# A change to a kernel

A Trainium2 kernel in Tile. Each change is traced through the code before it is run; then its result is given, and at the end why.

## The inputs

From the reference program:

~~~python
D_MODEL = 2048
BATCH = 1
SEQ = 256
DEPTH = 4
N_MIXERS = 4
N_SSD = (DEPTH + 3) // 4
N_FOX = (DEPTH + 2) // 4
N_MLA = (DEPTH + 1) // 4
N_S5 = DEPTH // 4
ALPHA = (2.0 * DEPTH) ** 0.25
BETA = (8.0 * DEPTH) ** -0.25
LN_EPS = 1e-5
RMS_EPS = 1e-6
Q_BLOCK = 128
SSD_EXPAND = 2
SSD_D_INNER = SSD_EXPAND * D_MODEL
SSD_HEADDIM = 64
SSD_HEADS = SSD_D_INNER // SSD_HEADDIM
SSD_GROUPS = 8
SSD_STATE = 128
SSD_CONV = 4
SSD_CHUNK = 128
SSD_CONV_DIM = SSD_D_INNER + 2 * SSD_GROUPS * SSD_STATE
SSD_IN_DIM = SSD_D_INNER + SSD_CONV_DIM + SSD_HEADS
DT_PROJ_SCALE = 0.1
FOX_HEADS = 16
FOX_HEAD_DIM = D_MODEL // FOX_HEADS
FOX_WIDTH = FOX_HEADS * FOX_HEAD_DIM
FOX_IN_DIM = 4 * FOX_WIDTH + FOX_HEADS
FGATE_PROJ_SCALE = 0.1
MLA_HEADS = 16
MLA_Q_RANK = 512
MLA_KV_RANK = 512
MLA_NOPE = 128
MLA_ROPE = 64
MLA_V = 128
MLA_WIDTH = MLA_HEADS * MLA_V
MLA_IN_DIM = MLA_Q_RANK + MLA_KV_RANK + MLA_ROPE + MLA_WIDTH
ROPE_BASE = 10000.0
S5_WIDTH = D_MODEL
S5_GROUP = 16
~~~

The reference program's inputs, by name, type and shape:

~~~text
x: float32 [1, 256, 2048]
positions: int32 [1, 256]
ln_g: float32 [4, 2048]
ln_b: float32 [4, 2048]
ssd_w_in: float32 [1, 2048, 10304]
ssd_conv_w: float32 [1, 4, 6144]
ssd_conv_b: float32 [1, 6144]
ssd_dt_bias: float32 [1, 64]
ssd_a_log: float32 [1, 64]
ssd_d: float32 [1, 64]
ssd_norm_w: float32 [1, 4096]
ssd_w_out: float32 [1, 4096, 2048]
fox_w_in: float32 [1, 2048, 8208]
fox_f_bias: float32 [1, 16]
fox_w_out: float32 [1, 2048, 2048]
mla_w_in: float32 [1, 2048, 3136]
mla_q_norm: float32 [1, 512]
mla_kv_norm: float32 [1, 512]
mla_w_q_up: float32 [1, 512, 3072]
mla_w_kv_up: float32 [1, 512, 4096]
mla_w_out: float32 [1, 2048, 2048]
s5_w_in: float32 [1, 2048, 4096]
s5_lambda_re: float32 [1, 128, 64]
s5_lambda_im: float32 [1, 128, 64]
s5_log_step: float32 [1, 128]
s5_b_re: float32 [1, 128, 64, 16]
s5_b_im: float32 [1, 128, 64, 16]
s5_c_re: float32 [1, 128, 16, 64]
s5_c_im: float32 [1, 128, 16, 64]
s5_d: float32 [1, 2048]
s5_w_glu: float32 [1, 2048, 2048]
s5_b_glu: float32 [1, 2048]
s5_w_out: float32 [1, 2048, 2048]
~~~

## The kernel

This version passes the check below. Parts that the changes do not touch are left out, as marked.

~~~python
import heapq
import math
from contextlib import ExitStack
import numpy as np
import concourse.bass as bass
import concourse.tile as tile
from concourse import mybir
from concourse.masks import make_identity
F32 = mybir.dt.float32
F32R = mybir.dt.float32r
I32 = mybir.dt.int32
AF = mybir.ActivationFunctionType
# ... lines 13 to 15 left out
P = 128
# ... lines 17 to 24 left out
class Core:
    def __init__(self, tc, ctx, A):
        self.tc, self.nc, self.A = tc, tc.nc, A
        nc = self.nc
        pool = lambda name, bufs=1, **kw: ctx.enter_context(tc.tile_pool(name=name, bufs=bufs, **kw))
# ... lines 30 to 34 left out
        self.dp = pool("dram", 1, space=bass.MemoryType.DRAM)
# ... lines 36 to 60 left out
    def store_res(self):
        self.res_d = self.dp.tile([T, D], F32, name="res_d")
# ... lines 63 to 68 left out
    def raw(self, shape, name):
        first = self.short_raw or self.nraw % 7 < 3
        self.nraw += 1
        return self.wp.tile(shape, F32, tag="raw" if first else "rawb", bufs=3 if first else 4, name=name)
    def half(self, src, i, n=2048):
# ... lines 74 to 78 left out
        hi = self.wp.tile([P, n // 2], F32R, tag="whi", bufs=4, name="whi")
        lo = self.wp.tile([P, n // 2], F32R, tag="wlo", bufs=4, name="wlo")
# ... lines 81 to 90 left out
    def acc(self, name="acc"):
        return self.ps.tile([P, 512], F32, tag="acc", bufs=4, name=name)
    def aux(self, name="aux"):
        return self.ps.tile([P, 512], F32, tag="aux", bufs=4, name=name)
    def proj_T_steps(self, src, hT, ps, m=P):
# ... lines 96 to 103 left out
    def proj_T(self, src, hT, ps, m=P):
        for _ in self.proj_T_steps(src, hT, ps, m):
            pass
    def proj_tok(self, srcs, aT, n=512, mid=None, before=None):
        ps = [self.acc("pt0"), self.acc("pt1")]
        N = 2 * len(srcs)
        h = 0
        hooked = bool(self.hooks)
        while h < N:
# ... lines 113 to 116 left out
            ws = [self.half(srcs[(h + i) // 2], (h + i) % 2, 4 * n) for i in range(m)]
# ... lines 118 to 134 left out
    def proj_Tk(self, srcs, aT, each=None):
        ps = [self.acc("pk0"), self.acc("pk1")]
        mm = self.nc.tensor.matmul
        n = len(srcs)
        for q, src in enumerate(srcs):
# ... lines 140 to 155 left out
    def rsqrt(self, v, n, tag):
# ... lines 157 to 160 left out
        for it in range(3):
            t = self.tp.tile([P, n], F32, tag=tag + "t", name="nt")
            y = self.tp.tile([P, n], F32, tag=tag + "y", name="ny", bufs=4)
# ... lines 164 to 168 left out
    def rsqrt_half(self, h, tag):
# ... lines 170 to 173 left out
        for it in range(3):
            t = self.tp.tile([P, 1], F32, tag=tag + "t", name="nt")
            y = self.tp.tile([P, 1], F32, tag=tag + "y", name="ny", bufs=4)
# ... lines 177 to 204 left out
        nc, A = self.nc, self.A
# ... lines 206 to 217 left out
    def out_layer(self, li, parts, out=None):
        nc = self.nc
        V = nc.vector
# ... lines 221 to 268 left out
        def load_gb(h):
# ... lines 270 to 273 left out
            t = self.wp.tile([P, 2, 512], F32, tag="rawb", bufs=4, name="gb")
# ... lines 275 to 318 left out
    def attend(self, logits, V, h, finish, shift=None):
# ... lines 320 to 354 left out
def ssd(C, hT, out):
    nc, A = C.nc, C.A
    mm, tr = nc.tensor.matmul, nc.tensor.transpose
    G, E, NH = 8, 8, 64
    with C.tc.tile_pool(name="ssd", bufs=1) as sp, C.tc.tile_pool(name="ssd_t", bufs=1) as tp:
        arena = C.cp.tile([P, 4096], F32, tag="hres", name="arena")
        small = {}
        for k, shape in (("cw", [P, 48, 4]), ("cb", [P, 48]), ("nw", [P, 32]), ("dtb", [NH, 1]), ("alog", [NH, 1])):
            small[k] = sp.tile(shape, F32, name=k)
        cw, cb, nw, dtb = (small[k] for k in ("cw", "cb", "nw", "dtb"))
        dsk = sp.tile([P, NH], F32, name="dsk")
        a = sp.tile([NH, 1], F32, name="a")
        upm = sp.tile([P, P], F32, name="upm")
# ... lines 368 to 379 left out
        yT = C.new_yT(sp, 32)
        acsT = sp.tile([NH, T], F32, name="acsT")
        tok = sp.tile([P, 6, NH], F32, name="tok")
        dt_t, acs_t, dte, eacs = [tok[:, c] for c in range(2)], [tok[:, 2 + c] for c in range(2)], tok[:, 4], tok[:, 5]
        def bc(x, g):
# ... lines 385 to 387 left out
        def conv(src, ti, pool_tag, bufs):
            ps = C.acc("cps")
            C.proj_T(src, hT, ps[:, 0:T])
            c = tp.tile([P, T], F32, tag="conv", name="conv", bufs=2)
# ... lines 392 to 394 left out
            r = tp.tile([P, T], F32, tag=pool_tag, name=pool_tag, bufs=bufs)
# ... lines 396 to 398 left out
        def decays():
# ... lines 400 to 409 left out
            for c in range(2):
                cs = slice(c * P, (c + 1) * P)
# ... lines 412 to 422 left out
        def decay(g):
            rows = tp.tile([P, 512], F32, tag="rows", name="rows", bufs=1)
# ... lines 425 to 433 left out
        def group(g):
# ... lines 435 to 445 left out
            def scores():
                cbp = C.aux("cbp")
                for c in range(2):
                    cs = slice(c * P, (c + 1) * P)
# ... lines 450 to 464 left out
            def inputs():
# ... lines 466 to 468 left out
                for c in range(2):
                    nc.scalar.copy(xs[:, c], xp[c])
                    nc.vector.tensor_tensor(heads(xdt[:, c]), heads(xp[c]), bc(dt_t[c], g), op=ALU.mult)
                nc.gpsimd.tensor_tensor(heads(xdd), heads(xdt[:, 0]), bc(dte, g), op=ALU.mult)
                for c in range(2):
                    nc.gpsimd.tensor_tensor(heads(xs[:, c]), heads(xs[:, c]), bc(dsk, g), op=ALU.mult)
# ... lines 475 to 495 left out
            def across():
# ... lines 497 to 499 left out
                nc.vector.tensor_tensor(heads(off), heads(ops), bc(eacs, g), op=ALU.mult)
# ... lines 501 to 508 left out
                if g == G - 1:
# ... lines 510 to 526 left out
        for g in range(G):
            group(g)
        return C.out_layer(0, lambda cb, **kw: C.proj_tok([A["ssd_o"][cb, q] for q in range(8)], yT, **kw), out)
def fox(C, hT, out):
    nc, A = C.nc, C.A
    H = 16
    with C.tc.tile_pool(name="fox", bufs=1) as fp, C.tc.tile_pool(name="fox_t", bufs=2) as tp, C.tc.tile_pool(name="s5p", bufs=1) as pp:
        C.lt = tp
        mask = C.causal(fp)
        V = [fp.tile([P, 2, 512], F32, tag=f"V{g}", name=f"V{g}") for g in range(4)]
        def v_strip(cb):
            ps = C.proj_tok([A["fox_v"][cb, q] for q in range(4)], hT)
            for t in range(2):
                nc.scalar.copy(V[cb][:, t], ps[t])
        v_strip(0)
        fb = fp.tile([H, 1], F32, name="fb")
        nc.sync.dma_start(fb, A["fox_fb"])
        fps = C.acc("fps")
        C.proj_T(A["fox_f"], hT, fps[0:H, 0:T], m=H)
        x, lf, one = V[2][0:H, 0, 0:T], V[2][0:H, 0, T:], V[2][0:H, 1, 0:T]
        nc.vector.tensor_scalar(x, fps[0:H, 0:T], fb, None, op0=ALU.add)
        l1 = C.softplus_neg_abs(x, T, H, V[3].rearrange("p a b -> p (a b)"))
        nc.vector.scalar_tensor_tensor(lf, x, 0.0, l1, op0=ALU.min, op1=ALU.subtract)
        nc.vector.memset(one, 1.0)
        cum = fp.tile([H, T], F32, name="cum")
        nc.vector.tensor_tensor_scan(cum, one, lf, 0.0, op0=ALU.mult, op1=ALU.add)
        cq = fp.tile([P, H, 2], F32, name="cq")
        def turn_cum():
            cps = C.aux("cps")
            for t in range(2):
                nc.tensor.transpose(cps[:, t * H:(t + 1) * H], cum[:, t * P:(t + 1) * P], C.ident[0:H, 0:H])
            nc.vector.tensor_copy(cq, cps[:, 0:2 * H].rearrange("p (t h) -> p h t", t=2))
        C.defer(3, turn_cum)
        for cb in range(1, 4):
            v_strip(cb)
        yT = ([None] * H, [None] * H)
        steps = s5_params(C, pp)
        next(steps)
        sc = P ** -0.5
        def head(h):
            row = tp.tile([1, T], F32, tag="row", name="row")
            nc.gpsimd.dma_start(row, cum[h:h + 1, :])
            ck = tp.tile([P, 2, P], F32, tag="ck", name="ck")
            nc.gpsimd.partition_broadcast(ck.rearrange("p a b -> p (a b)"), row)
            ckm = tp.tile([P, 2, P], F32, tag="ckm", name="ckm")
            nc.gpsimd.tensor_tensor(ckm, ck, mask, op=ALU.add)
            next(steps)
            qk = []
            for nm in ("fox_q", "fox_k"):
                ps = C.acc(nm)
                C.proj_T(A[nm][h], hT, ps[:, 0:T])
                s = tp.tile([P, T], F32, tag=nm, name=nm)
                nc.scalar.copy(s, ps[:, 0:T])
                qk.append(s)
            q, k = qk
            def logits():
                lps = C.aux("lps")
                mm = nc.tensor.matmul
                mm(lps[:, 0:128], q[:, 0:128], k[:, 0:128], start=True, stop=True)
                mm(lps[:, 128:256], q[:, 128:256], k[:, 128:256], start=True, stop=True)
                mm(lps[:, 256:384], q[:, 128:256], k[:, 0:128], start=True, stop=True)
                lg = tp.tile([P, 384], F32, tag="lg", name="lg")
                nc.vector.scalar_tensor_tensor(lg[:, 0:256], lps[:, 0:256], sc, ckm.rearrange("p a b -> p (a b)"),
                                               op0=ALU.mult, op1=ALU.subtract)
                nc.vector.scalar_tensor_tensor(lg[:, 256:384], lps[:, 256:384], sc, ck[:, 0, :], op0=ALU.mult, op1=ALU.subtract)
                return lg
            def finish(o):
                if h % 4 == 0:
                    g = h // 4
                    for i, tag in enumerate((f"V{g - 1}" if g else "y0h", f"y{g}l")):
                        t = fp.tile([P, 4, T], F32R, tag=tag, name=f"y{g}{i}")
                        yT[i][h:h + 4] = [t[:, n] for n in range(4)]
                y = tp.tile([P, T], F32, tag="yf", name="yf")
                nc.vector.scalar_tensor_tensor(y, o[:, 0:T], 0.5, th, op0=ALU.mult, op1=ALU.mult)
                C.split(yT[0][h], yT[1][h], y)
            C.defer(1, C.attend(logits, lambda: V[h // 4], h % 4, finish, shift=cq[:, h, :]))
            zps = C.acc("zps")
            C.proj_T(A["fox_z"][h], hT, zps[:, 0:T])
            th = tp.tile([P, T], F32, tag="th", name="th")
            nc.scalar.activation(th, zps[:, 0:T], AF.Tanh, scale=0.5)
# ... lines 607 to 612 stand in the diff
PI_B = round((TWO_PI - PI_A) * 2.0 ** 21) / 2.0 ** 21
PI_C = float(np.float32(TWO_PI - PI_A - PI_B))
ROUND = 1.5 * 2.0 ** 23
PI_MAX = 3.1415925
def reduce_angle(nc, r, k, ang):
    nc.vector.tensor_scalar(k, ang, 1.0 / TWO_PI, ROUND, op0=ALU.mult, op1=ALU.add)
    nc.vector.tensor_scalar(k, k, ROUND, None, op0=ALU.subtract)
    nc.vector.scalar_tensor_tensor(r, k, -PI_A, ang, op0=ALU.mult, op1=ALU.add)
    nc.vector.scalar_tensor_tensor(r, k, -PI_B, r, op0=ALU.mult, op1=ALU.add)
    nc.vector.scalar_tensor_tensor(r, k, -PI_C, r, op0=ALU.mult, op1=ALU.add)
    nc.vector.tensor_scalar(r, r, PI_MAX, -PI_MAX, op0=ALU.min, op1=ALU.max)
def mla(C, hT, out):
    nc, A = C.nc, C.A
    H, R, NR = 16, 64, 512
    mm = nc.tensor.matmul
    with C.tc.tile_pool(name="mla", bufs=1) as mp, C.tc.tile_pool(name="mla_t", bufs=2) as tp:
        C.lt = tp
        mask = C.causal(mp)
        pos_i = mp.tile([P, 2], I32, name="pos_i")
        nc.sync.dma_start(pos_i, A["pos"])
        frq = mp.tile([P, 32], F32, name="frq")
        nc.sync.dma_start(frq, A["inv_freq"])
        qn = mp.tile([P, 2, 4], F32, name="qn")
        nc.sync.dma_start(qn, A["mla_nT"])
        pos = mp.tile([P, 2], F32, name="pos")
        nc.vector.tensor_copy(pos, pos_i)
        ang = mp.tile([P, 2, 32], F32, name="ang")
        for t in range(2):
            nc.vector.tensor_scalar(ang[:, t], frq, pos[:, t:t + 1], None, op0=ALU.mult)
        red = mp.tile([P, 2, 32], F32, name="red")
        kk = mp.tile([P, 2, 32], F32, name="kk")
        reduce_angle(nc, red, kk, ang)
        sin = mp.tile([P, 2, 32], F32, name="sin")
        cos = mp.tile([P, 2, 32], F32, name="cos")
        nc.scalar.activation(sin, red, AF.Sin)
        half_pi = mp.tile([P, 1], F32, name="half_pi")
        nc.vector.memset(half_pi, math.pi / 2)
        nc.scalar.activation(kk, red, AF.Abs)
        nc.scalar.activation(cos, kk, AF.Sin, bias=half_pi, scale=-1.0)
        def rope(dst, src, t, n):
            c = cos[:, t, None, :].to_broadcast([P, n, 32])
            s = sin[:, t, None, :].to_broadcast([P, n, 32])
            u = tp.tile([P, 8, 32], F32, tag="ru", name="ru")[:, 0:n]
            v = tp.tile([P, 8, 32], F32, tag="rv", name="rv")[:, 0:n]
            nc.vector.tensor_tensor(u, src[:, :, 0:32], c, op=ALU.mult)
            nc.vector.tensor_tensor(v, src[:, :, 32:64], s, op=ALU.mult)
            nc.vector.tensor_tensor(dst[:, :, 0:32], u, v, op=ALU.subtract)
            u = tp.tile([P, 8, 32], F32, tag="ru", name="ru")[:, 0:n]
            v = tp.tile([P, 8, 32], F32, tag="rv", name="rv")[:, 0:n]
            nc.vector.tensor_tensor(u, src[:, :, 0:32], s, op=ALU.mult)
            nc.vector.tensor_tensor(v, src[:, :, 32:64], c, op=ALU.mult)
            nc.vector.tensor_tensor(dst[:, :, 32:64], u, v, op=ALU.add)
        lat = mp.tile([P, 2, 2 * NR + R], F32, tag="lat", name="lat")
        c0 = 0
        for si, n in enumerate(LAT_STRIPS):
            ps = C.proj_tok([A[f"mla_lat{si}"][q] for q in range(4)], hT, n=n)
            for t in range(2):
                nc.scalar.copy(lat[:, t, c0:c0 + n], ps[t][:, 0:n])
            c0 += n
        sq = mp.tile([P, 4], F32, name="sq")
        for t in range(2):
            for l in range(2):
                junk = tp.tile([P, NR], F32, tag="qr", name="junk")
                nc.scalar.activation(junk, lat[:, t, l * NR:(l + 1) * NR], AF.Square, accum_out=sq[:, 2 * t + l:2 * t + l + 1])
        ms = mp.tile([P, 4], F32, name="ms")
        nc.vector.tensor_scalar(ms, sq, 1.0 / NR, RMS_EPS, op0=ALU.mult, op1=ALU.add)
        rs = C.rsqrt(ms, 4, "rms")
        for t in range(2):
            for l in range(2):
                x = lat[:, t, l * NR:(l + 1) * NR]
                nc.vector.tensor_scalar(x, x, rs[:, 2 * t + l:2 * t + l + 1], None, op0=ALU.mult)
        latT = []
        for l in range(2):
            hi = [mp.tile([P, T], F32R, name=f"lh{l}{k}") for k in range(4)]
            lo = [mp.tile([P, T], F32R, name=f"ll{l}{k}") for k in range(4)]
            for half in range(2):
                pt = C.aux("latp")
                for j in range(2):
                    for t in range(2):
                        k0 = l * NR + (2 * half + j) * P
                        nc.tensor.transpose(pt[:, j * T + t * P:j * T + (t + 1) * P], lat[:, t, k0:k0 + P], C.ident)
                for j in range(2):
                    kb = 2 * half + j
                    src, w = pt[:, j * T:(j + 1) * T], qn[:, l, kb:kb + 1]
                    nc.scalar.activation(hi[kb], src, AF.Copy, scale=w)
                    nc.vector.scalar_tensor_tensor(lo[kb], src, w, hi[kb], op0=ALU.mult, op1=ALU.subtract)
            latT.append((hi, lo))
        kr = mp.tile([P, 2, 2, R], F32, name="kr")
        kpe = mp.tile([P, T], F32, name="kpe")
        kps = C.aux("kps")
        for t in range(2):
            rope(kr[:, t, 0:1], lat[:, t, None, 2 * NR:], t, 1)
            nc.vector.tensor_copy(kr[:, t, 1], kr[:, t, 0])
            nc.tensor.transpose(kps[:, t * P:(t + 1) * P], kr[:, t].rearrange("p a b -> p (a b)"), C.ident)
        nc.scalar.copy(kpe, kps[:, 0:T])
        zs = [mp.tile([P, T], F32, name=f"zs{h}") for h in range(H)]
        for h in range(H):
            zps = C.acc("zps")
            C.proj_T(A["mla_z"][h], hT, zps[:, 0:T])
            th = tp.tile([P, T], F32, tag="th", name="th")
            nc.scalar.activation(th, zps[:, 0:T], AF.Tanh, scale=0.5)
            nc.vector.scalar_tensor_tensor(zs[h], th, 1.0, zps[:, 0:T], op0=ALU.add, op1=ALU.mult)
        qpe = mp.tile([P, 8, T], F32, tag="lat", name="qpe")
        for s in range(2):
            ps = C.proj_tok([A["mla_qr"][s, 0]], latT[0])
            for t in range(2):
                qr = tp.tile([P, 8, R], F32, tag="qr", name="qr")
                rope(qr, ps[t].rearrange("p (a b) -> p a b", a=8), t, 8)
                pt = C.aux("qrp")
                for k in range(4):
                    nc.tensor.transpose(pt[:, k * P:(k + 1) * P], qr[:, 2 * k:2 * k + 2].rearrange("p a b -> p (a b)"), C.ident)
                nc.scalar.copy(qpe[:, 4 * s:4 * s + 4, t * P:(t + 1) * P], pt.rearrange("p (k b) -> p k b", k=4))
        yT = C.new_hT()
        sc = (P + R) ** -0.5
        def head(h, q, k, V):
            b = 64 * (h % 2)
            qr, kr_ = qpe[b:b + 64, h // 2], kpe[b:b + 64]
            def logits():
                lps = C.aux("lps")
                for d, qt, kt in ((0, 0, 0), (1, 1, 1), (2, 1, 0)):
                    o, a, e = lps[:, d * P:(d + 1) * P], slice(qt * P, (qt + 1) * P), slice(kt * P, (kt + 1) * P)
                    mm(o, q[:, a], k[:, e], start=True, stop=False)
                    mm(o, qr[:, a], kr_[:, e], start=False, stop=True)
                lg = tp.tile([P, 384], F32, tag="lg", name="lg")
                nc.vector.scalar_tensor_tensor(lg[:, 0:256], lps[:, 0:256], sc, mask.rearrange("p a b -> p (a b)"),
                                               op0=ALU.mult, op1=ALU.subtract)
                nc.vector.tensor_scalar(lg[:, 256:384], lps[:, 256:384], sc, None, op0=ALU.mult)
                return lg
            def finish(o):
                y = tp.tile([P, T], F32, tag="yf", name="yf")
                nc.vector.scalar_tensor_tensor(y, o[:, 0:T], 0.5, zs[h], op0=ALU.mult, op1=ALU.mult)
                C.split(yT[0][h], yT[1][h], y)
            return C.attend(logits, lambda: V[0], h % 4, finish)
        for g in range(4):
            qs, ks, Vs = [], [], []
            for nm, l, dst in (("mla_qn", 0, qs), ("mla_kn", 1, ks)):
                for c, ps in enumerate(C.proj_Tk([A[nm][g, 0]], latT[l])):
                    s = tp.tile([P, T], F32, tag=nm, name=nm, bufs=5)
                    nc.scalar.copy(s, ps)
                    dst.append(s)
            for c in range(4):
                C.defer(1 + c, head(4 * g + c, qs[c], ks[c], Vs))
            V = tp.tile([P, 2, 512], F32, tag="Vg", name="Vg")
            Vs.append(V)
            for t, ps in enumerate(C.proj_tok([A["mla_v"][g, 0]], latT[1])):
                nc.scalar.copy(V[:, t], ps)
        return C.out_layer(2, lambda cb, **kw: C.proj_tok([A["mla_o"][cb, q] for q in range(4)], yT, **kw), out)
LN2_HI = 0.693359375
LN2_LO = math.log(2.0) - LN2_HI
def s5_params(C, sp):
    nc, A = C.nc, C.A
    V, G = nc.vector, nc.gpsimd
# ... lines 765 to 772 stand in the diff
    qr, qi = sp.tile([P, NJ], F32, name="qr"), sp.tile([P, NJ], F32, name="qi")
    lre, lim, ls = (C.s5_in[:, i] for i in range(3))
    s2k, ki = ki, ki.bitcast(I32)
    def expm1(x):
        V.tensor_scalar(x, x, -88.1, 88.8, op0=ALU.max, op1=ALU.min)
        V.tensor_scalar(k, x, 1.0 / math.log(2.0), ROUND, op0=M, op1=Ad)
        V.tensor_scalar(k, k, ROUND, None, op0=Sb)
        V.scalar_tensor_tensor(r, k, -LN2_HI, x, op0=M, op1=Ad)
        V.scalar_tensor_tensor(r, k, -LN2_LO, r, op0=M, op1=Ad)
        V.tensor_scalar(pm, r, 1.0 / 5040, None, op0=M)
        for f in (720, 120, 24, 6, 2, 1):
            V.scalar_tensor_tensor(pm, pm, 1.0 / f, r, op0=Ad, op1=M)
        V.tensor_scalar(ki, k, 127.0, 2.0 ** 23, op0=Ad, op1=M)
    expm1(ls)
    step = ls
    V.scalar_tensor_tensor(step, pm, 1.0, s2k, op0=Ad, op1=M)
    V.tensor_tensor(ar, lre, step, op=M)
    V.tensor_tensor(ai, lim, step, op=M)
    expm1(ar)
    V.tensor_tensor(e1, pm, s2k, op=M)
    V.tensor_tensor(er, e1, s2k, op=Ad)
    V.scalar_tensor_tensor(e1, s2k, -1.0, e1, op0=Ad, op1=Ad)
    reduce_angle(nc, r, k, ai)
    h, h2 = ar, ai
    V.tensor_scalar(h, r, 0.5, None, op0=M)
    V.tensor_tensor(h2, h, h, op=M)
    V.tensor_scalar(sn, h2, 1.0 / math.factorial(13), None, op0=M)
    for n in (11, 9, 7, 5, 3):
        V.scalar_tensor_tensor(sn, sn, (-1.0) ** (n // 2) / math.factorial(n), h2, op0=Ad, op1=M)
    V.scalar_tensor_tensor(sn, sn, 1.0, h, op0=Ad, op1=M)
    V.tensor_scalar(cs, h2, -1.0 / math.factorial(14), None, op0=M)
    for n in (12, 10, 8, 6, 4, 2):
        V.scalar_tensor_tensor(cs, cs, (-1.0) ** (n // 2) / math.factorial(n), h2, op0=Ad, op1=M)
    cm = h
    V.scalar_tensor_tensor(cm, sn, -2.0, sn, op0=M, op1=M)
    V.scalar_tensor_tensor(sn, cs, 1.0, sn, op0=Ad, op1=M)
    V.tensor_scalar(sn, sn, 2.0, None, op0=M)
    pw = sp.tile([P, 5, 2, NJ], F32, name="pw")
    V.memset(pw[:, 0, 0], 1.0)
    V.memset(pw[:, 0, 1], 0.0)
    br, bi = pw[:, 1, 0], pw[:, 1, 1]
    V.scalar_tensor_tensor(br, cm, 1.0, er, op0=Ad, op1=M)
    V.scalar_tensor_tensor(bi, sn, -1.0, er, op0=M, op1=M)
    V.scalar_tensor_tensor(u, cm, 1.0, e1, op0=Ad, op1=M)
    V.tensor_tensor(u, u, cm, op=Ad)
    V.tensor_tensor(qr, lre, lre, op=M)
    V.tensor_tensor(qi, lim, lim, op=M)
    V.tensor_tensor(qr, qr, qi, op=Ad)
    V.reciprocal(cs, qr)
    w = e1
    V.tensor_tensor(qr, u, lre, op=M)
    V.scalar_tensor_tensor(w, bi, -1.0, lim, op0=M, op1=M)
    V.tensor_tensor(qr, qr, w, op=Ad)
    V.tensor_tensor(qr, qr, cs, op=M)
    V.scalar_tensor_tensor(qi, bi, -1.0, lre, op0=M, op1=M)
    V.tensor_tensor(w, u, lim, op=M)
    V.tensor_tensor(qi, qi, w, op=Sb)
    V.tensor_tensor(qi, qi, cs, op=M)
    for n in range(2, 5):
        a, b = pw[:, n - 1, 0], pw[:, n - 1, 1]
        G.tensor_tensor(u, a, br, op=M)
        G.tensor_tensor(w, b, bi, op=M)
        G.tensor_tensor(pw[:, n, 0], u, w, op=Sb)
        G.tensor_tensor(u, a, bi, op=M)
        G.tensor_tensor(w, b, br, op=M)
        G.tensor_tensor(pw[:, n, 1], u, w, op=Ad)
    for n in range(4):
        at = sp.tile([P, 2, 2, NJ], F32, tag="pn", name="at", bufs=2)
        for c in range(2):
            G.tensor_copy(at[:, 0, c], pw[:, 4, 0] if n == 0 else qa[0])
        if n == 0:
            qa, qb = (u, pm), (k, r)
            G.tensor_copy(qa[0], pw[:, 4, 0])
            G.tensor_copy(qa[1], pw[:, 4, 1])
        G.tensor_copy(at[:, 1, 0], qa[1])
        G.tensor_scalar(at[:, 1, 1], qa[1], -1.0, 0.0, op0=M, op1=Ad)
        G.dma_start(C.A_d[:, n], at)
        if n < 3:
            G.tensor_tensor(qb[0], qa[0], pw[:, 4, 0], op=M)
            G.tensor_tensor(w, qa[1], pw[:, 4, 1], op=M)
            G.tensor_tensor(qb[0], qb[0], w, op=Sb)
            G.tensor_tensor(qb[1], qa[0], pw[:, 4, 1], op=M)
# ... lines 855 to 874 stand in the diff
        t0 = sp.tile([P, 4, 5, 16], F32, tag="t0", name="t0")
        t1 = sp.tile([P, 4, 5, 16], F32, tag="t1", name="t1")
        G.tensor_tensor(t0[:, :, 0], bre, q(qr), op=M)
        G.tensor_tensor(t1[:, :, 0], bim, q(qi), op=M)
        G.tensor_tensor(bb[:, 0], t0[:, :, 0], t1[:, :, 0], op=Sb)
        G.tensor_tensor(t0[:, :, 0], bre, q(qi), op=M)
        G.tensor_tensor(t1[:, :, 0], bim, q(qr), op=M)
        G.tensor_tensor(bb[:, 1], t0[:, :, 0], t1[:, :, 0], op=Ad)
        d = bd[n % 2]
        for b in range(2):
            rows = slice(64 * b, 64 * b + 64)
            G.tensor_copy(d[rows, :, :, 16 * b:16 * b + 16], bb[rows].rearrange("p c j i -> p j c i"))
        def outer(dst, re, im, nk, rev):
            pk = pw[:, 0:4][:, ::-1] if rev else pw
            L = lambda c: pk[:, :, c, js].rearrange("p k j -> p j k")[:, :, :, None].to_broadcast([P, 4, nk, 16])
            X = lambda x: x[:, :, None, :].to_broadcast([P, 4, nk, 16])
            a, b = t0[:, :, 0:nk], t1[:, :, 0:nk]
            G.tensor_tensor(a, L(0), X(re), op=M)
            G.tensor_tensor(b, L(1), X(im), op=M)
            G.tensor_tensor(dst[:, 0], a, b, op=Ad)
            a, b = t0[:, :, 0:nk], t1[:, :, 0:nk]
            G.tensor_tensor(a, L(0), X(im), op=M)
            G.tensor_tensor(b, L(1), X(re), op=M)
            if rev:
                G.tensor_tensor(dst[:, 1], a, b, op=Sb)
            else:
                G.tensor_tensor(dst[:, 1], b, a, op=Sb)
        st = sp.tile([P, 2, 4, 4, 16], F32, tag="st", name="wn", bufs=2)
        outer(st, bb[:, 0], bb[:, 1], 4, True)
        wp = C.aux("wp").rearrange("p (q b c f) -> p q b c f", q=2, b=2, c=2)
        for qq in range(2):
            for c in range(2):
# ... lines 907 to 930 stand in the diff
    L, NC = 4, 64
    if C.W_d is None:
        with C.tc.tile_pool(name="s5p", bufs=1) as pp:
            for _ in s5_params(C, pp):
                pass
    with C.tc.tile_pool(name="s5", bufs=1) as sp, C.tc.tile_pool(name="s5_t", bufs=1) as tp:
        dT = sp.tile([P, KB], F32, name="dT")
        bg = sp.tile([P, KB], F32, name="bg")
        nc.sync.dma_start(dT, A["s5_dT"])
        nc.sync.dma_start(bg, A["s5_bgT"])
        a4 = sp.tile([P, 4, 2, 2, 4, 16], F32, name="a4s")
# ... lines 942 to 950 stand in the diff
            v = nc.vector
            def mac(dst, src, n, fs, w):
                shape = [P, 2, 16 * len(fs)] + ([w] if w else [])
                f0, f1 = 2 * hf + fs[0], 2 * hf + fs[-1] + 1
                ar, ai = (a4[:, n, i, :, f0:f1].rearrange("p c f j -> p c (f j)") for i in range(2))
                if w:
                    ar, ai = (z[:, :, :, None].to_broadcast(shape) for z in (ar, ai))
                t = tp.tile([P, 2, 512], F32, tag="sc", name="sc", bufs=2)
                size = 32 * len(fs) * (w or 1)
                t0, t1 = ((t[:, i, 0:size].rearrange("p (c j m) -> p c j m", c=2, m=w) if w else
                           t[:, i, 0:size].rearrange("p (c j) -> p c j", c=2)) for i in range(2))
                v.tensor_tensor(t0, src, ar, op=ALU.mult)
                v.tensor_tensor(t1, src[:, ::-1], ai, op=ALU.mult)
                v.tensor_tensor(t0, t0, t1, op=ALU.add)
                v.tensor_tensor(dst, dst, t0, op=ALU.add)
            for k in range(1, 4):
                for f in range(2):
                    mac(x[:, :, f, :, :, k], x[:, :, f, :, :, k - 1], 0, (f,), 16)
                    yield
            fj = lambda m: x[:, :, :, :, m, 3].rearrange("p c f j -> p c (f j)")
            for m in range(1, 16):
                mac(fj(m), fj(m - 1), 3, (0, 1), 0)
                if m % 2:
                    yield
            for k in range(3):
                for f in range(2):
                    mac(x[:, :, f, :, 1:, k], x[:, :, f, :, 0:15, 3], k, (f,), 15)
                    yield
        def u_strip(ft, each):
            x = sp.tile([P, L, 4, NC], F32, tag=f"ux{ft}", name=f"ux{ft}")
            srcs = [A["s5_u"][ft, q] for q in range(4)]
            if C.hooks:
                xt = tp.tile([P, 2, 512], F32, tag="sc", name="xt", bufs=2)
                for t, ps in enumerate(C.proj_tok(srcs, hT)):
                    (nc.scalar.copy if t else nc.vector.tensor_copy)(xt[:, t], ps)
                us = []
                for gq in range(4):
                    if gq % 2 == 0:
                        ua = C.aux("ua")
                    us.append(ua[:, gq % 2 * T:(gq % 2 + 1) * T])
                    for t in range(2):
                        tr(us[gq][:, t * P:(t + 1) * P], xt[:, t, gq * P:(gq + 1) * P], C.ident)
            else:
                us = C.proj_Tk(srcs, hT, each)
            if ft == 0:
                C.store_res()
                X[0] = C.cp.tile([P, 2, 2, 16, NC], F32, tag="hres", name="X0")
            for gq, ps in enumerate(us):
                nc.scalar.copy(x[:, :, gq], ps.rearrange("p (c s) -> p s c", s=L))
            ut = tp.tile([P, 2, 8, L, 16], F32, tag="ut", name="ut")
            for hq in range(2):
                tp1 = C.aux("tp1")
                for s in range(L):
                    tr(tp1[:, s * P:(s + 1) * P], x[:, s, 2 * hq:2 * hq + 2].rearrange("p a c -> p (a c)"), C.ident)
                src = tp1.rearrange("p (s g i) -> p s g i", s=L, g=8)
                nc.vector.tensor_copy(ut[:, hq].rearrange("p g s i -> p s g i"), src)
            un = sp.tile([P, 4, 4, NC], F32, tag=f"un{ft}", name=f"un{ft}")
            for hq in range(2):
                tp2 = C.aux("tp2")
                for g in range(4):
                    tr(tp2[:, g * P:(g + 1) * P], ut[:, hq, 2 * g:2 * g + 2].rearrange("p e s i -> p (e s i)"), C.ident)
                nc.scalar.copy(un[:, :, 2 * hq:2 * hq + 2].rearrange("p g a c -> p g (a c)"), tp2.rearrange("p (g c) -> p g c", g=4))
# ... lines 1013 to 1019 stand in the diff
                        for c in range(2):
                            for b in range(2):
                                for e in range(2):
                                    rows = slice(64 * e, 64 * e + 64)
                                    c0 = ((g * 2 + q) * 2 + c) * NC
                                    mm(vp[e][64 * b:64 * b + 64, c0:c0 + NC], w[rows, g, q, b, c], un[rows, 2 * h2 + g, 2 * q + b],
                                       start=True, stop=True)
                for e in range(2):
                    src = vp[e].rearrange("p (j c k) -> p j c k", j=4, c=2)
                    dst = X[ft // 2][:, :, ft % 2, 8 * h2 + e:8 * h2 + 8:2].rearrange("p c j k -> p j c k")
                    (nc.scalar.copy if e else nc.vector.tensor_copy)(dst, src)
        u_strip(0, None)
        u_strip(1, None)
        C.share_lo = True
        sa, sb = scan(0), scan(1)
        u_strip(2, lambda: next(sa, None))
        u_strip(3, lambda: next(sa, None))
        for _ in sa:
            pass
        zs = [sp.tile([P, 4, T], F32, tag=f"zs{k}", name=f"zs{k}") for k in range(4)]
        zs = [zs[k // 4][:, k % 4] for k in range(KB)]
        def z_tiles():
            for kb in range(KB):
                zps = C.acc("zps")
                yield from C.proj_T_steps(A["s5_z"][kb], hT, zps[:, 0:T])
                th = tp.tile([P, T], F32, tag="th", name="th", bufs=3)
                nc.scalar.activation(th, zps[:, 0:T], AF.Tanh, scale=0.5)
                nc.vector.scalar_tensor_tensor(zs[kb], th, 1.0, zps[:, 0:T], op0=ALU.add, op1=ALU.mult)
        yh, yl = [None] * KB, [None] * KB
        def y_tiles():
            for ft in range(4):
                xs = sp.tile([P, 2, 16, NC], F32, tag="xs", name="xs")
# ... lines 1052 to 1063 stand in the diff
                                rows = slice(64 * e, 64 * e + 64)
                                c0 = ((g % 2) * 4 + 2 * q + b) * NC
                                o = yp[g // 2][rows, c0:c0 + NC]
                                mm(o, tm[rows, g, q, b], U[ft][rows, g, 2 * q + b], start=True, stop=False)
                                mm(o[:, 1:], pm[:, g % 2, q, e, b], xs[:, b, 4 * g + 2 * q + e, 0:NC - 1], start=False, stop=True)
                            yield
                ys = tp.tile([P, 4, 4, NC], F32, tag="sc", name="ys", bufs=2)
                for k in range(2):
                    (nc.scalar.copy if k else nc.vector.tensor_copy)(ys[:, 2 * k:2 * k + 2].rearrange("p g a c -> p (g a c)"), yp[k])
                yt = tp.tile([P, 2, L, 8, 16], F32, tag="ut", name="yt")
                for hq in range(2):
                    yp2 = C.aux("yp2")
                    for g in range(4):
                        tr(yp2[:, g * P:(g + 1) * P], ys[:, g, 2 * hq:2 * hq + 2].rearrange("p a c -> p (a c)"), C.ident)
                    src = yp2.rearrange("p (g r i) -> p g r i", g=8, r=L)
                    (nc.scalar.copy if hq else nc.vector.tensor_copy)(yt[:, hq].rearrange("p r g i -> p g r i"), src)
                yf = [tp.tile([P, T], F32, tag=f"yf{gq}", name=f"yf{gq}") for gq in range(4)]
                for hq in range(2):
                    yp3 = C.aux("yp3")
                    for r in range(L):
                        tr(yp3[:, r * P:(r + 1) * P], yt[:, hq, r].rearrange("p g i -> p (g i)"), C.ident)
                    src = yp3.rearrange("p (r a c) -> p a r c", r=L, a=2)
                    for a in range(2):
                        gq = 2 * hq + a
                        kb = 4 * gq + ft
                        dst = yf[gq].rearrange("p (c r) -> p r c", r=L)
                        nc.vector.scalar_tensor_tensor(dst, uX[ft][:, :, gq], dT[:, kb:kb + 1], src[:, a], op0=ALU.mult, op1=ALU.add)
                h4 = sp.tile([P, 4, T], F32R, tag=f"ux{ft}", name=f"yh4{ft}")
                l4 = sp.tile([P, 4, T], F32R, tag=f"un{ft}", name=f"yl4{ft}")
                for gq in range(4):
                    kb = 4 * gq + ft
                    yh[kb], yl[kb] = h4[:, gq], l4[:, gq]
                    nc.scalar.activation(yf[gq], yf[gq], AF.Gelu_apprx_tanh)
                    C.split(yh[kb], yl[kb], yf[gq])
                yield
        zg, yg = z_tiles(), y_tiles()
        for i in range(4 * 16):
            next(zg)
            if i % 5 == 4:
                next(sb, None)
        n = 0
        for i, _ in enumerate(zg):
            if i % 5 == 4:
                next(sb, None)
            while n * 192 < i * 68:
                next(yg, None)
                n += 1
        for _ in yg:
            pass
        C.share_lo = False
        y2 = C.new_hT()
        order = [4 * gq + ft for ft in range(4) for gq in range(4)]
        for kb in range(KB):
            gps = C.acc("gps")
            C.proj_T(A["s5_glu"][kb], (yh, yl), gps[:, 0:T])
            s = tp.tile([P, T], F32, tag="th", name="sg", bufs=3)
            nc.scalar.activation(s, gps[:, 0:T], AF.Sigmoid, bias=bg[:, kb:kb + 1])
            y = tp.tile([P, T], F32, tag="th", name="yg", bufs=3)
            nc.vector.tensor_tensor(y, yh[kb], yl[kb], op=ALU.add)
            nc.vector.scalar_tensor_tensor(s, s, 0.5, zs[kb], op0=ALU.mult, op1=ALU.mult)
            nc.vector.tensor_tensor(y, y, s, op=ALU.mult)
            C.split(y2[0][kb], y2[1][kb], y)
        C.load_res(C.res_d)
        return C.out_layer(3, lambda cb, **kw: C.proj_tok([A["s5_o"][cb, q] for q in range(4)], y2, **kw), out)
LAT_STRIPS = (364, 362, 362)
LAYERS = {0: ssd, 1: fox, 2: mla, 3: s5}
def body(tc, A, out, layers=(0, 1, 2, 3)):
    nc = tc.nc
    with ExitStack() as ctx:
        C = Core(tc, ctx, A)
        hT = C.first_hT()
        if layers[0] != 0:
            C.load_res(A["x"])
            C.load_small()
        C.W_d = None
        for n, li in enumerate(layers):
            hT = LAYERS[li](C, hT, out if n == len(layers) - 1 else None)
def t_blocks(w, m=P):
    K, Cn = w.shape
    return np.ascontiguousarray(w.reshape(K // P, P, Cn // m, m).transpose(2, 1, 0, 3).reshape(Cn // m, P, K // P * m))
def k_blocks(w, n=512):
    K, Cn = w.shape
    return np.ascontiguousarray(w.reshape(K // 512, 4, P, Cn // n, n).transpose(3, 0, 2, 1, 4).reshape(Cn // n, K // 512, P, 4 * n))
def prep(inp):
# ... lines 1148 to 1195 left out
    def pairs(a):
        r = a.shape[2:]
# ... lines 1198 to 1201 left out
    bc = [pairs(g["s5_b_re"][0]), pairs(g["s5_b_im"][0])] + [pairs(g[k][0].transpose(0, 2, 1)) for k in ("s5_c_re", "s5_c_im")]
    o["s5_bc"] = np.ascontiguousarray(np.stack(bc).reshape(4, P, 16, 4, 16).transpose(2, 1, 0, 3, 4))
    return o
def kernel(**inputs):
# ... lines 1206 to 1209 left out
    A = {k[3:]: nc.dram_tensor(k, v.shape, mybir.dt.from_np(v.dtype), kind="ExternalInput").ap() for k, v in arrays.items()}
# ... lines 1211 to 1215 left out
~~~

## The check

Each version is built for the chip and then run in the instruction-level simulator with its race detector on. The run must end, and the outputs must be finite and agree with the reference within bounds. A version can fail by a data race, a semaphore race, a deadlock, NaN or inf, wrong values, a read of memory that it has not written, or a refusal by the build. The simulator fills memory that was never written with NaN and refuses most reads of bytes that still belong to an earlier tile. Tile gives a tile its slot at its first write; tiles of one tag take their slots in the order in which the code first writes them, while other ready work may be reordered; a deadlock over slots is found when the kernel is built.

## Change 1, to the kernel above

~~~diff
--- before.py
+++ after.py
@@ -607,6 +607,8 @@
             nc.vector.scalar_tensor_tensor(th, th, 1.0, zps[:, 0:T], op0=ALU.add, op1=ALU.mult)
         for h in range(H):
             head(h)
+        for _ in steps:
+            pass
         return C.out_layer(1, lambda cb, **kw: C.proj_tok([A["fox_o"][cb, q] for q in range(4)], yT, **kw), out)
 TWO_PI = 2.0 * math.pi
 PI_A = 6.28125
@@ -765,8 +767,8 @@
     M, Ad, Sb = ALU.mult, ALU.add, ALU.subtract
     NJ = 64
     C.W_d = C.dp.tile([4, 2, P, 2, 512], F32, name="W_d")
-    C.P_d = C.dp.tile([4, 2, 64, 4, 4, 2, 64], F32, name="P_d")
-    C.T_d = C.dp.tile([4, 2, 4, 16, 4, 4, 64], F32, name="T_d")
+    C.P_d = C.dp.tile([16, 2, 64, 2, 4, 64], F32, name="P_d")
+    C.K_d = C.dp.tile([4, 4, 4, 16, 2, 112], F32, name="K_d")
     C.A_d = C.dp.tile([P, 4, 2, 2, NJ], F32, name="A_d")
     work = [sp.tile([P, 8, NJ], F32, tag="st", name="work", bufs=2) for _ in range(2)]
     lre, lim, ls, k, r, pm, ki, ar, ai, e1, er, sn, cs, u = (work[i // 8][:, i % 8] for i in range(14))
@@ -855,20 +857,17 @@
             G.tensor_tensor(w, qa[1], pw[:, 4, 0], op=M)
             G.tensor_tensor(qb[1], qb[1], w, op=Ad)
             qa, qb = qb, qa
-    zero = sp.tile([P, 512], F32, tag="wt", name="zero", bufs=2)
-    G.memset(zero, 0.0)
-    for f in range(4):
-        for k in range(2):
-            nc.sync.dma_start(C.T_d[f].rearrange("e s i h b f -> (e s i) (h b f)")[:, k * 512:(k + 1) * 512], zero)
     bd = [sp.tile([P, 4, 2, 32], F32, name=f"bd{n}") for n in range(2)]
-    for t in bd:
+    kt = [sp.tile([64, 2, 112], F32, name=f"kt{n}") for n in range(2)]
+    for t in bd + kt:
         G.memset(t, 0.0)
+    stores = []
     yield
     for n in range(16):
         ft, gh = n // 4, n % 4
         js = slice(4 * n, 4 * n + 4)
         bc = sp.tile([P, 4, 4, 16], F32, tag="bc", name="bc", bufs=2)
-        nc.sync.dma_start(bc, A["s5_bc"][n])
+        G.dma_start(bc, A["s5_bc"][n])
         bre, bim, cre, cim = (bc[:, i] for i in range(4))
         q = lambda x: x[:, js, None].to_broadcast([P, 4, 16])
         bb = sp.tile([P, 2, 4, 16], F32, tag="bb", name="bb")
@@ -907,24 +906,22 @@
                 nc.tensor.transpose(wp[:, qq, :, c, :], st[:, c, 2 * qq:2 * qq + 2].rearrange("p e s i -> p (e s i)"), C.ident)
         wt = sp.tile([P, 512], F32, tag="wt", name="wt", bufs=2)
         nc.scalar.copy(wt, wp.rearrange("p q b c f -> p (q b c f)"))
-        nc.sync.dma_start(C.W_d[ft, gh // 2, :, gh % 2], wt)
         pn = sp.tile([P, 2, 4, 5, 16], F32, tag="pn", name="pn", bufs=2)
         outer(pn, cre, cim, 5, False)
-        for c in range(2):
-            for b in range(2):
-                nc.sync.dma_start(C.P_d[ft, c, :, gh, :, b], pn[64 * b:64 * b + 64, c, :, 1:5].rearrange("p j r i -> p j (r i)"))
+        G.dma_start(C.P_d[n].rearrange("b p c j f -> (b p) (c j) f"), pn[:, :, :, 1:5].rearrange("p c j r i -> p (c j) (r i)"))
+        for dst, src in stores:
+            G.dma_start(dst, src)
         kp = C.aux("kp")
         for qq in range(2):
             for e in range(2):
                 for c in range(2):
                     nc.tensor.matmul(kp[32 * qq:32 * qq + 32, e * 64:(e + 1) * 64], d[:, 2 * qq + e, c],
                                      pn[:, c, 2 * qq + e, 0:4].rearrange("p r i -> p (r i)"), start=c == 0, stop=c == 1)
-        kt = sp.tile([64, 2, 64], F32, tag="kt", name="kt", bufs=2)
-        V.tensor_copy(kt, kp[0:64, 0:128].rearrange("p (e f) -> p e f", e=2))
-        for s in range(4):
-            for e in range(2):
-                nc.sync.dma_start(C.T_d[ft, e, s, :, gh].rearrange("i b f -> b i f")[:, :, s * 16:], kt[:, e, 0:(4 - s) * 16])
+        V.tensor_copy(kt[n % 2][:, :, 48:], kp[0:64, 0:128].rearrange("p (e f) -> p e f", e=2))
+        stores = [(C.W_d[ft, gh // 2, :, gh % 2], wt), (C.K_d[ft, gh].rearrange("b i e f -> (b i) e f"), kt[n % 2])]
         yield
+    for dst, src in stores:
+        G.dma_start(dst, src)
 def s5(C, hT, out):
     nc, A = C.nc, C.A
     mm, tr = nc.tensor.matmul, nc.tensor.transpose
@@ -942,9 +939,11 @@
         nc.sync.dma_start(a4.rearrange("p n k c f j -> p (n k c f j)"), C.A_d.rearrange("p n k c j -> p (n k c j)"))
         X = [None, sp.tile([P, 2, 2, 16, NC], F32, name="X1")]
         uX, U = [], []
-        def mats(src):
+        def mats(*srcs):
             t = C.raw([P, 1024], "mats")
-            nc.sync.dma_start(t, src)
+            for r, cols, src in srcs:
+                d = t[r:r + src.shape[0], cols]
+                nc.sync.dma_start(d if len(src.shape) == 2 else d.rearrange("p (a b) -> p a b", b=src.shape[2]), src)
             return t
         def scan(hf):
             x = X[hf].rearrange("p c f j (m k) -> p c f j m k", k=4)
@@ -1013,7 +1012,7 @@
             uX.append(x)
             U.append(un)
             for h2 in range(2):
-                w = mats(C.W_d[ft, h2].rearrange("p g f -> p (g f)")).rearrange("p (g q b c f) -> p g q b c f", g=2, q=2, b=2, c=2)
+                w = mats((0, slice(0, 1024), C.W_d[ft, h2].rearrange("p g f -> p (g f)"))).rearrange("p (g q b c f) -> p g q b c f", g=2, q=2, b=2, c=2)
                 vp = [C.aux("vp0"), C.aux("vp1")]
                 for g in range(2):
                     for q in range(2):
@@ -1052,12 +1051,16 @@
                 for b in range(2):
                     for c in range(2):
                         nc.sync.dma_start(xs[64 * c:64 * c + 64, b], X[ft // 2][64 * b:64 * b + 64, c, ft % 2])
-                tm = mats(C.T_d[ft].rearrange("e s i h b f -> (e s i) (h b f)")).rearrange("p (g q b f) -> p g q b f", g=4, q=2, b=2)
+                kd = C.K_d[ft].rearrange("g b i e f -> e i (g b) f")
+                tm = mats(*((64 * e + 16 * s, slice(0, 1024), kd[e, :, :, 48 - 16 * s:112 - 16 * s]) for e in range(2) for s in range(L)))
+                tm = tm.rearrange("p (g q b f) -> p g q b f", g=4, q=2, b=2)
                 yp = [C.aux("yp0"), C.aux("yp1")]
                 for g in range(4):
                     if g % 2 == 0:
-                        pm = mats(C.P_d[ft].rearrange("c p h j b f -> (c p) h (j b f)")[:, g:g + 2]).rearrange(
-                            "p (g q e b f) -> p g q e b f", g=2, q=2, e=2, b=2)
+                        pm = mats(*((64 * c, slice(512 * k + 256 * b, 512 * k + 256 * b + 256),
+                                     C.P_d[4 * ft + g + k, b, :, c].rearrange("p j f -> p (j f)"))
+                                    for c in range(2) for k in range(2) for b in range(2)))
+                        pm = pm.rearrange("p (g b q e f) -> p g q e b f", g=2, q=2, e=2, b=2)
                     for q in range(2):
                         for b in range(2):
                             for e in range(2):
~~~

### Trace

1. Hunks in order.
   - `fox`: `for _ in steps: pass` after the 16 heads.
   - `s5_params` head: `P_d` becomes [16,2,64,2,4,64]; `T_d` gives way to `K_d` [4,4,4,16,2,112].
   - Setup: the `zero` tile (tag `wt`) and its stores into `T_d` go; two fixed tiles `kt0`, `kt1` of [64,2,112] are zeroed; `stores = []`; at the top of the loop body, the `bc` load moves to the gpsimd queue.
   - Loop body: one store of `pn` to `P_d[n]`; the stores of `wt` and `kt` are held back one trip; a final flush follows the loop.
   - `s5`: `mats` takes several (row, columns, source) triples; the `W_d`, `K_d` and `P_d` reads are rewritten.

2. Does the generator finish? There is one `yield` after setup and one per n. `fox` calls `next(steps)` once before the heads, then once per head. Head 0 runs n=0 and head 15 runs n=15, stopping at the last `yield`. The stores of n=15 then lie in the code after the loop. The added `for _ in steps: pass` runs exactly that code, inside the `with` that holds pool `s5p`, before `out_layer`. Without `fox`, `for _ in s5_params(C, pp)` exhausts the generator. All 16 store pairs are emitted.

3. Do the held stores meet a reused `wt`? Tag `wt` has `bufs=2`. Trip 0: `wt0` is written, `stores` is empty, then the list gets `wt0`. Trip 1: `wt1` is written in the other slot, then the store of `wt0` is emitted. Trip 2: `wt2` needs the slot of `wt0`, whose last reader was emitted in trip 1. Trip 15: `wt15` needs the slot of `wt13`, stored in trip 14. Each slot's release precedes its next first write in code order, so no slot cycle arises. The removed `zero` also used this tag; its absence only frees a turn.

4. `kt[n % 2]`: trip 0 copies into `kt0`. Trip 1 emits the store of `kt0`, then copies into `kt1`. Trip 2 emits the store of `kt1`, then copies into `kt0`, whose store was emitted in trip 1. The write after that read is on a tracked tile, and the wait is generated. The copy writes `[:, :, 48:]`, 112-48 = 64 columns, from `kp[0:64, 0:128]` viewed as [64,2,64]. Columns 0:48 keep the zero of `G.memset(t, 0.0)` throughout. Every byte stored has been written.

5. Shapes of the `K_d` store: `K_d[ft, gh]` is [4,16,2,112], and `(b i) e f` gives [64,2,112], equal to `kt`. Partition meaning: `kp[32*qq...]` with `bd` columns `16*b + i` gives 32qq+16b+i, so the merged b of size 4 is (q b). Column blocks are e. This agrees with the old layout.

6. Is the Toeplitz read the same matrix? Old: T[s, f] = K[f-16s] for f >= 16s, zero below. New: the slice `48 - 16 * s:112 - 16 * s` starts at 48-16s, and stored element 48+x is K[x]. Element f reads K[f-16s] when f >= 16s and the zero pad otherwise. s=0 reads 48:112, all of K. s=1 reads 32:96, 16 zeros and 48 values. s=3 reads 0:64, 48 zeros and 16 values. The bounds hold and the values agree.

7. `kd`: `"g b i e f -> e i (g b) f"`. The strides are b = 16·224 = 3584 and g = 4·3584, so (g b) merges to 16. `kd[e, :, :, ...]` is [16,16,64]. In `mats`, `d = t[64e+16s : +16, 0:1024]` is viewed with b=64 as [16,16,64]. The row starts 0,16,32,48,64,...,112 cover 128 rows. Columns go as (g,(q b),f), the view `p (g q b f)`. Row order is (e s i), the old `(e s i)`. The tile is fully written before the matmuls read it. Each destination partition comes from dim 0 only, as the Trainium skill's SBUF page requires.

8. `P_d` store: `P_d[n]` viewed `(b p) (c j) f`: p stride 512, b stride 64·512, so 128 rows; c stride 256, j stride 64, so 8; f 64. Source `pn[:, :, :, 1:5]`: c stride 320, j stride 80, mergeable to 8; (r i) is 64 contiguous. Both sides are [128,8,64]. The rows of `pn` are 64b+p, as the old `pn[64 * b:64 * b + 64, ...]`. Powers 1 to 4 are kept.

9. `pm` read: for ft=0, g=0, the triples with c=0,1; k=0,1; b=0,1 write rows 64c..64c+63 and columns 512k+256b..+256. These eight pieces tile 128x1024. The source `P_d[4*ft+g+k, b, :, c]` is [64,4,64] and flattens to 256. The last trip, ft=3, g=2, k=1, has index 15, the last row. Column = 512g+256b+64j+f with j=2q+e; the view `p (g b q e f)` gives 512g+256b+128q+64e+f. The operand `pm[:, g % 2, q, e, b]` is therefore the same [128,64] block as before, with unit step.

10. `W_d`: `mats((0, slice(0, 1024), ...))` has a 2-D source [128,1024], takes the plain branch and equals the old call. Each [ft, gh//2, :, gh%2] region is stored once. For n=15 that is [3,1,:,1], flushed in step 2.

11. Could the gpsimd queue block itself? In trip n it issues the `bc` load, computes, stores `pn`, then stores `wt` and `kt` of n-1. Those wait on the scalar copy and the Vector copy of trip n-1, which depend on PE work of n-1 and on gpsimd work of n-1. All of that is earlier in code order. `bc` has two buffers; `bc` n needs the readers of n-2, also earlier. No wait points forward. The loads and stores do not transpose, so the software path is legal for them.

12. Descriptors on the Pool queue: the `pn` store has 128·8 = 1024 runs of 256 B, about 64 per engine on each side. Is the ring carveout exceeded? The debugging page gives 16 KiB per partition and the DMA page puts each ring on 16 partitions: 256 KiB, or 16384 descriptors of 16 B. One store fits many times over.

13. DRAM ordering: the `s5` reads on `nc.sync` follow stores from gpsimd. A shared issuing order would prove nothing, as the Trainium skill's DMA page says that DMAs are not ordered. `W_d`, `P_d` and `K_d` are tiles of the DRAM pool, so the generated semaphores order reads after stores. No printed line still uses `T_d`.

14. SBUF: `kt` goes from 2·512 B to 2·896 B, 768 B more per partition while `s5p` is open. The total cannot be formed, as the pools of `Core` are left out; the growth is small. PSUM tags and counts are unchanged, and `mats` still makes one `C.raw` call per tile.

15. Weighing: the riskiest new access is the shifted read of `K_d`. It closes on `48 - 16 * s:112 - 16 * s` with the zeroed columns 0:48, and its n=15 data closes on `for _ in steps`. No fault was found in shapes, slots or order. What remains is space and builder behaviour that is not printed. The forecast is a pass.

Verdict before the run: it passes the check (chance of passing: 88 in 100).

### Result

The version passed the check.

## Why change 1 passed

A near version produced NaN or inf:

~~~text
NonfiniteError: W_d_7872 has 65536 nan elements, 50%
~~~

From that version to this one:

~~~diff
--- before.py
+++ after.py
@@ -608,4 +608,6 @@
         for h in range(H):
             head(h)
+        for _ in steps:
+            pass
         return C.out_layer(1, lambda cb, **kw: C.proj_tok([A["fox_o"][cb, q] for q in range(4)], yT, **kw), out)
 TWO_PI = 2.0 * math.pi
~~~

The easiest place to break is the end of the generator. The change holds each trip's `stores` until the next trip, so the pair for n=15 is issued only by `for dst, src in stores:` after the last `yield`. `s5_params` yields 17 times, once after setup and once per n. `fox` calls `next(steps)` once before the heads and once in each of 16 heads, which stops it at that last `yield`. The added `for _ in steps: pass` runs the tail while pool `s5p` is still open. This rule comes from the code: a generator's tail runs only if it is resumed again.

The near version lacks only those two lines. Its message, 65536 NaN elements and 50%, implies 131072 elements, which is one read of `C.W_d[ft, h2]`: 128 rows of 1024. The NaN half is 128 times 512, one missing `wt` store. The code gives that as n=15, `C.W_d[3, 1, :, 1]`; the message does not print the index. `K_d[3, 3]` would be unwritten too, though its read comes later (not run).

The kernel before the change needed no such resumption, because it issued every store before the trip's `yield`.

On a chip. No chip run of this version is shown, and a pass in the simulator leaves that open.

The trace in hindsight. The forecast was right. Step 2 decided it: it counted one setup yield and 16 trip yields against the calls in `fox`, and closed on the added loop. Step 10 tied n=15 to `[3,1,:,1]`, the region that fits the near version's message. Recomputed: `P_d` strides 512 and 256, `K_d` stride 3584, the shifted slices 48:112 to 0:64, 1024 runs of 256 B, and 768 B of growth. The run settles step 14's open space doubt, which rested on left-out pools, and in the simulator the ordering of DRAM stores and reads in step 13, which rested on Tile's dependency tracking.

To carry over. When a generator's stores are deferred past its `yield`, count the yields against every caller's `next` calls and check that something resumes it once more, so that the final flush runs before its data is read.
